# A change to a kernel

A Trainium2 kernel in Tile. Each change is traced through the code before it is run; then its result is given, and at the end why.

## The inputs

From the reference program:

~~~python
D_MODEL = 1024
BATCH = 1
SEQ = 2048
DEPTH = 1
MIX_WIDTH = D_MODEL
ATTN_WIDTH = MIX_WIDTH // 2
SGU_WIDTH = MIX_WIDTH - ATTN_WIDTH
HEAD_DIM = 64
N_Q_HEADS = ATTN_WIDTH // HEAD_DIM
N_KV_HEADS = 2
Q_PER_KV = N_Q_HEADS // N_KV_HEADS
KV_WIDTH = N_KV_HEADS * HEAD_DIM
WINDOW = 128
BLOCK = 128
ROPE_THETA = 500000.0
ROT_DIM = HEAD_DIM // 4
SGU_CHUNK = 128
N_SGU_GROUPS = 4
SGU_GROUP_DIM = SGU_WIDTH // N_SGU_GROUPS
D_FF = -(-8 * D_MODEL // (3 * 256)) * 256
IN_WIDTH = ATTN_WIDTH + 2 * KV_WIDTH + 2 * SGU_WIDTH
LN_EPS = 1e-5
ALPHA = (2.0 * DEPTH) ** 0.25
BETA = (8.0 * DEPTH) ** -0.25
kernel_name = "hybrid_swa_sink_gmlp_deepnorm_block"
_drawn_inputs = setup_inputs
def setup_inputs(seed: int = 0) -> dict:
    key = jax.random.key(seed)
    ks = jax.random.split(key, 24)
    f32 = jnp.float32
    L = DEPTH
    def nrm(k, shape, scale):
        return jax.random.normal(k, shape, f32) * scale
    x = jax.random.normal(ks[0], (BATCH, SEQ, D_MODEL), f32)
    positions = jnp.broadcast_to(jnp.arange(SEQ, dtype=jnp.int32)[None, :], (BATCH, SEQ))
    col_scale = jnp.concatenate([
        jnp.ones((ATTN_WIDTH + KV_WIDTH,), f32),
        jnp.full((KV_WIDTH,), BETA, f32),
        jnp.full((2 * SGU_WIDTH,), BETA, f32)])
    w_in = nrm(ks[1], (L, D_MODEL, IN_WIDTH), D_MODEL ** -0.5) * col_scale
    return {
        "x": x,
        "positions": positions,
        "ln_in_g": 1.0 + nrm(ks[2], (D_MODEL,), 0.02),
        "ln_in_b": nrm(ks[3], (D_MODEL,), 0.02),
        "w_in": w_in,
        "b_in": nrm(ks[4], (L, IN_WIDTH), 0.02),
        "attn_sinks": nrm(ks[5], (L, N_Q_HEADS), 0.5),
        "sgu_ln_g": 1.0 + nrm(ks[6], (L, SGU_WIDTH), 0.02),
        "sgu_ln_b": nrm(ks[7], (L, SGU_WIDTH), 0.02),
        "sgu_w": nrm(ks[8], (L, N_SGU_GROUPS, SGU_CHUNK, SGU_CHUNK), 0.5 * SGU_CHUNK ** -0.5),
        "sgu_b": 1.0 + nrm(ks[9], (L, N_SGU_GROUPS, SGU_CHUNK), 0.1),
        "w_out": nrm(ks[10], (L, MIX_WIDTH, D_MODEL), BETA * MIX_WIDTH ** -0.5),
        "b_out": nrm(ks[11], (L, D_MODEL), 0.02),
        "ln_mix_g": 1.0 + nrm(ks[12], (L, D_MODEL), 0.02),
        "ln_mix_b": nrm(ks[13], (L, D_MODEL), 0.02),
        "w_gate": nrm(ks[14], (L, D_MODEL, D_FF), BETA * D_MODEL ** -0.5),
        "w_up": nrm(ks[15], (L, D_MODEL, D_FF), BETA * D_MODEL ** -0.5),
        "w_down": nrm(ks[16], (L, D_FF, D_MODEL), BETA * D_FF ** -0.5),
        "ln_ffn_g": 1.0 + nrm(ks[17], (L, D_MODEL), 0.02),
        "ln_ffn_b": nrm(ks[18], (L, D_MODEL), 0.02),
    }
def setup_inputs(seed=0):
    import zlib
    import numpy as np
    out = dict(_drawn_inputs(seed))
    spreads = {}
    factors = {'ln_in_g': 2.76,
     'ln_in_b': 2.896,
     'b_in': 6.45,
     'attn_sinks': 64.0,
     'sgu_ln_g': 64.0,
     'sgu_ln_b': 64.0,
     'sgu_b': 4.612,
     'b_out': 11.341,
     'ln_mix_g': 7.935,
     'ln_mix_b': 7.599,
     'ln_ffn_g': 8.228,
     'ln_ffn_b': 8.338}
    for name, (base, spread) in spreads.items():
        noise = np.random.default_rng([zlib.crc32(name.encode()), seed]).standard_normal(out[name].shape)
        drawn = base * np.exp(spread * noise) if base else spread * noise
        out[name] = __import__('jax').numpy.asarray(drawn.astype(out[name].dtype))
    for name, factor in factors.items():
        out[name] = (out[name] * factor).astype(out[name].dtype)
    return out
~~~

## The kernel

This version passes the check below. Parts that the changes do not touch are left out, as marked.

~~~python
from contextlib import ExitStack
import concourse.bass as bass
import concourse.tile as tile
from concourse import mybir
from concourse.masks import make_identity
from concourse._compat import with_exitstack
F32 = mybir.dt.float32
F32R = mybir.dt.float32r
I32 = mybir.dt.int32
U32 = mybir.dt.uint32
AF = mybir.ActivationFunctionType
ALU = mybir.AluOpType
PSUM = bass.MemoryType.PSUM
MAN = {mybir.EngineType.Pool}
DRAM = bass.MemoryType.DRAM
P = 128
S = 2048
D = 1024
NT = S // P
KT = D // P
NQ = 8
NKV = 2
G = NQ // NKV
HD = 64
ROT = 16
HALF = ROT // 2
ATTN = 512
QKV = 768
SGW = 512
NH = SGW // P
DFF = 2816
NF = DFF // P
ALPHA = 2.0 ** 0.25
EPS = 1e-5
NEG = -1e30
SCALE = HD ** -0.5
HTOK = S // 2
HTT = HTOK // P
THETA = 500000.0
GROUPS = ((0, 6), (6, 8), (14, 8))
PI_SAFE = 3.1415925
HALF_PI = 1.5707963267948966
INV_2PI = 0.15915494309189535
MAGIC = 12582912.0
def f32b(ap):
    return ap.bitcast(F32)
def two_pi_parts():
    import math
    from fractions import Fraction
    rest = Fraction("6.283185307179586476925286766559005768394")
    parts = []
    for _ in range(3):
        m, e = math.frexp(float(rest))
        q = Fraction(math.floor(m * 2 ** 11)) * Fraction(2) ** (e - 11)
        parts.append(float(q))
        rest -= q
    return parts + [float(rest)]
@with_exitstack
def hybrid_block(ctx, tc, x, pos, ln_col, ln_in_g, ln_in_b, wqkv, wsu, wsv, b_qkv, b_su, b_sv, sinks,
# ... lines 60 to 62 left out
    V, A, PL, PE, SP = nc.vector, nc.scalar, nc.gpsimd, nc.tensor, nc.sync
    def pool(stack, name, bufs, **kw):
        return stack.enter_context(tc.tile_pool(name=name, bufs=bufs, reuse_waits="tile", **kw))
    dram = pool(ctx, "dram", 1, space=DRAM)
    mixd = [[dram.tile([P, NH, P], F32, name=f"mix_{i}_{j}") for j in range(2)] for i in range(NT)]
    hTd = [dram.tile([P, 2, KT, 2, P], F32, name=f"hTd_{i}") for i in range(NT // 2)]
    t2d = dram.tile([P, 4, 512], F32, name="t2d")
    hd = [dram.tile([P, D], F32, name=f"hd_{i}") for i in range(NT)]
    vd_ = [dram.tile([P, SGW], F32, name=f"vd_{i}") for i in range(NT)]
    zd = [dram.tile([P, D], F32, name=f"zd_{i}") for i in range(NT)]
    h2d = [dram.tile([P, D], F32, name=f"h2d_{i}") for i in range(NT)]
    h2T = [dram.tile([P, KT, 512], F32, name=f"h2T_{i}") for i in range(NT // 4)]
    aD = [[dram.tile([P, n, HTOK], F32, name=f"aD_{f}_{h}") for h in range(2)] for f, n in GROUPS]
    tD = {nm: dram.tile([P, 4, n, 512], F32, name=f"tD_{nm}")
          for nm, n in [("h0", 4)] + [(f"d{g}", GROUPS[g][1] // 2) for g in range(len(GROUPS))]}
    accd = [[dram.tile([P, D], F32, name=f"accd_{g}_{i}") for i in range(NT)]
            for g in range(len(GROUPS) - 1)]
    fpos = {f0 + e: (g, e) for g, (f0, n) in enumerate(GROUPS) for e in range(n)}
    base = pool(ctx, "base", 1)
    small = pool(ctx, "small", 3)
    front = ExitStack()
    pst = ExitStack()
    bc = {q: pool(ctx, "bc_" + q, 1, side="right") for q in ("b22", "t3")}
    rawp = pool(front, "rawp", 4, side="right")
    bsvp = pool(front, "bsvp", 1, side="right")
    bsv = bsvp.tile([P, SGW], F32, name="bsv")
    wsp = bsvp.tile([P, NH, 2, P], F32R, name="wsp")
    ident = base.tile([P, P], F32, name="ident")
    make_identity(nc, ident)
    nhalf = base.tile([P, 1], F32, name="nhalf")
    V.memset(nhalf, -0.5)
    gcol = base.tile([P, NH], F32, name="gcol")
    bcol = base.tile([P, NH], F32, name="bcol")
    sucol = base.tile([P, NH], F32, name="sucol")
    mcol = base.tile([P, 2, KT], F32, name="mcol")
    lncol = base.tile([P, 2, KT], F32, name="lncol")
    xrs = base.tile([P, NT], F32, name="xrs")
    xnm = base.tile([P, NT], F32, name="xnm")
    def raw(name):
        return rawp.tile([P, D], F32, tag="raw", name=name)
    def bcast(row_ap, name, p=None, tag="cst"):
        t = (p or cst).tile([P, D], F32, tag=tag, name=name, **({"bufs": 1} if tag == "rq" else {}))
        SP.dma_start(t, row_ap.partition_broadcast(P))
        return t
    def moments(src, n=D, rs=None):
        c = n // 512
        st = small.tile([P, 2, 6], F32, tag="st", name="st")
        mv = small.tile([P, 2], F32, tag="mv", name="mv")
        ve = small.tile([P, 1], F32, tag="ve", name="ve")
        if rs is None:
            rs = small.tile([P, 1], F32, tag="rs", name="rs")
        for j in range(c):
            V.bn_stats(st[:, j, :], src[:, j * 512:(j + 1) * 512])
        V.bn_aggr(mv, st[:, :c, :])
        V.tensor_scalar(ve, mv[:, 1:2], EPS, None, ALU.add)
        PL.tensor_tensor(rs, ve, nhalf, ALU.pow)
        return mv[:, 0:1], rs
    def normalize(dst, src, n=D):
        mu, rs = moments(src, n)
        V.tensor_scalar(dst, src, mu, rs, ALU.subtract, ALU.mult)
    def x_stats(src, i):
        return moments(src, rs=xrs[:, i:i + 1])[0]
    def x_moments(src, i, mu=None):
        if mu is None:
            mu = x_stats(src, i)
        V.tensor_scalar(xnm[:, i:i + 1], mu, xrs[:, i:i + 1], -1.0, ALU.mult, ALU.mult)
    def x_normalize(t, i, eng=None):
        if eng is A:
            A.activation(t, t, AF.Identity, bias=xnm[:, i:i + 1], scale=xrs[:, i:i + 1])
        else:
            (eng or PL).tensor_scalar(t, t, xrs[:, i:i + 1], xnm[:, i:i + 1], ALU.mult, ALU.add)
    def affine(dst, z, g, b, eng=None):
        (eng or PL).tensor_tensor(dst, z, g, ALU.mult)
        (eng or PL).tensor_tensor(dst, dst, b, ALU.add)
    def ln_fused(dst, src, g, b, parts, store):
        mu, rs = moments(src)
        w = D // parts
        for j in range(parts):
            cs = slice(j * w, (j + 1) * w)
            V.scalar_tensor_tensor(dst[:, cs], src[:, cs], mu, g[:, cs], ALU.subtract, ALU.mult)
            V.scalar_tensor_tensor(dst[:, cs], dst[:, cs], rs, b[:, cs], ALU.mult, ALU.add)
            store(cs)
    def split_w(dst_hi, dst_lo, src, hi_eng, lo_eng):
        if hi_eng is A:
            A.activation(dst_hi, src, AF.Copy)
        else:
            hi_eng.tensor_copy(dst_hi, src)
        lo_eng.tensor_tensor(dst_lo, src, f32b(dst_hi), ALU.subtract)
    ps2 = pool(pst, "ps2", 2, space=PSUM)
    ps1 = pool(pst, "ps1", 4, space=PSUM)
    a1 = ExitStack()
    a1w = ExitStack()
    wqp = pool(a1w, "wqp", 1, side="right")
    cst = pool(a1w, "cst", 2, side="right")
    c1 = pool(a1, "c1", 1)
    wk = pool(a1, "wk", 2)
    xt = {}
    def load_x(i):
        t = raw(f"x{i}")
        SP.dma_start(t, x[i * P:(i + 1) * P, :])
        xt[i] = t
    posi = c1.tile([P, NT], I32, name="posi")
    load_x(0)
    load_x(1)
    SP.dma_start(lncol, ln_col)
    SP.dma_start(posi, pos)
    hT = {}
    def x_pair(m, between=None):
        for e in range(2):
            hT[2 * m + e] = wk.tile([P, 2, KT, P], F32R, tag="hT", bufs=3, name=f"hT{2 * m + e}")
        for c in range(2):
            if between and c:
                between()
            ps = ps2.tile([P, 2, 4, P], F32, tag="two", name=f"pst{m}_{c}")
            ks = slice(4 * c, 4 * c + 4)
            for k in range(4):
                for e in range(2):
                    PE.transpose(ps[:, e, k], xt[2 * m + e][:, (4 * c + k) * P:(4 * c + k + 1) * P],
                                 ident)
            for k in range(4):
                kk = 4 * c + k
                A.activation(ps[:, :, k], ps[:, :, k], AF.Identity, bias=lncol[:, 1, kk:kk + 1],
                             scale=lncol[:, 0, kk:kk + 1])
            for e in range(2):
                t = hT[2 * m + e]
                A.activation(t[:, 0, ks], ps[:, e], AF.Copy)
                V.tensor_tensor(t[:, 1, ks], ps[:, e], f32b(t[:, 0, ks]), ALU.subtract)
        for e in range(2):
            SP.dma_start(hTd[m][:, :, :, e, :], f32b(hT[2 * m + e]))
    def x_gain(i):
        t = xt.pop(i)
        PL.tensor_tensor(t, t, g_in, ALU.mult)
        PL.tensor_tensor(t, t, bo, ALU.add)
        SP.dma_start(hd[i], t)
    wq = [wqp.tile([P, 2, QKV], F32R, name=f"wq{k}") for k in range(KT)]
    rwq = {}
    def load_wq(k):
        tag, bufs = (("pT", 2), ("pT", 2), ("hl", 2), ("hl", 2), ("qs", 2), ("qs", 2),
                     ("qT", 1), ("hT", 3))[k]
        rwq[k] = wk.tile([P, QKV], F32, tag=tag, bufs=bufs, name=f"rq{k}")
        SP.dma_start(rwq[k], wqkv[:, k, :])
    def split_wq(k, eng=None):
        split_w(wq[k][:, 0, :], wq[k][:, 1, :], rwq[k], eng or A, V)
    for k in range(KT):
        load_wq(k)
    load_x(2)
    load_x(3)
    bqkv = c1.tile([P, QKV], F32, name="bqkv")
    SP.dma_start(bqkv, b_qkv.partition_broadcast(P))
    sink = c1.tile([P, NQ], F32, name="sink")
    SP.dma_start(sink, sinks.partition_broadcast(P))
    nsink = c1.tile([P, NQ], F32, name="nsink")
    g_in = bcast(ln_in_g, "g_in")
    bo = bcast(ln_in_b, "bo")
    bot = bcast(b_out, "bot", wk, "rq")
    SP.dma_start(bsv, b_sv.partition_broadcast(P))
    SP.dma_start(sucol, b_su)
    SP.dma_start(gcol, sgu_g)
    SP.dma_start(bcol, sgu_b)
    SP.dma_start(mcol, mix_col)
    cos2 = c1.tile([P, NT, 2, HALF], F32, name="cos2")
    sin2 = c1.tile([P, NT, 2, HALF], F32, name="sin2")
    def rotary():
        inv = c1.tile([P, HALF], F32, name="inv")
        for j in range(HALF):
            PL.memset(inv[:, j:j + 1], THETA ** (-2.0 * j / ROT))
        posf = c1.tile([P, NT], F32, name="posf")
        V.tensor_copy(posf, posi)
        ang = c1.tile([P, NT, HALF], F32, name="ang")
        V.tensor_tensor(ang, posf.unsqueeze(2).broadcast_to([P, NT, HALF]),
                        inv.unsqueeze(1).broadcast_to([P, NT, HALF]), ALU.mult)
        kk = c1.tile([P, NT, HALF], F32, name="kk")
        kh = c1.tile([P, NT, HALF], F32R, name="kh")
        kl = c1.tile([P, NT, HALF], F32, name="kl")
        parts = two_pi_parts()
        for r in range(2):
            if r:
                yield
            V.tensor_scalar(kk, ang, INV_2PI, MAGIC, ALU.mult, ALU.add)
            V.tensor_scalar(kk, kk, -MAGIC, None, ALU.add)
            if r == 0:
                V.tensor_copy(kh, kk)
                V.tensor_tensor(kl, kk, f32b(kh), ALU.subtract)
            for j, c in enumerate(parts):
                if r == 0 and j < 3:
                    V.scalar_tensor_tensor(ang, f32b(kh), -c, ang, ALU.mult, ALU.add)
                    V.scalar_tensor_tensor(ang, kl, -c, ang, ALU.mult, ALU.add)
                else:
                    V.scalar_tensor_tensor(ang, kk, -c, ang, ALU.mult, ALU.add)
        V.tensor_scalar(ang, ang, PI_SAFE, -PI_SAFE, ALU.min, ALU.max)
        yield
        A.activation(sin2[:, :, 1, :], ang, AF.Sin)
        A.activation(kk, ang, AF.Abs)
        V.tensor_scalar(kk, kk, -1.0, HALF_PI, ALU.mult, ALU.add)
        A.activation(cos2[:, :, 0, :], kk, AF.Sin)
        V.tensor_copy(cos2[:, :, 1, :], cos2[:, :, 0, :])
        V.tensor_scalar(sin2[:, :, 0, :], sin2[:, :, 1, :], -1.0, None, ALU.mult)
    def res_bias():
        V.scalar_tensor_tensor(bo, bot, 1.0 / ALPHA, bo, ALU.mult, ALU.add)
    def qbias():
        V.tensor_scalar(nsink, sink, -1.0, None, ALU.mult)
    curm = c1.tile([P, P], F32, name="curm")
    PL.memset(curm, 1.0)
    PL.affine_select(curm, curm, pattern=[[-1, P]], compare_op=ALU.is_ge, fill=0.0,
                     base=0, channel_multiplier=1)
    curb = curm.bitcast(U32).unsqueeze(1).broadcast_to([P, G, P])
    kT = c1.tile([P, NKV, 2, 3, P], F32R, name="kT")
    vd, vf = {}, {}
    qTt = {}
    pproj = {}
    def inproj(i, c0, c1_, nm):
        ps = ps1.tile([P, 512], F32, tag="one", name=f"p{nm}{i}")
        t = hT[i]
        for k in range(KT):
            for n, (a, b) in enumerate(((0, 0), (0, 1), (1, 0))):
                PE.matmul(ps[:, :c1_ - c0], t[:, a, k, :], wq[k][:, b, c0:c1_],
                          start=(k == 0 and n == 0), stop=(k == KT - 1 and n == 2))
        pproj[i, nm] = ps
    qks = {}
    NR = NQ + 2 * NKV
    def kv_post(i):
        ps = pproj.pop((i, "kv"))
        t = wk.tile([P, NR * HD + P], F32, tag="qs", name=f"qkv{i}")
        kk = [v_.rearrange("p (g d) -> p g d", g=NKV).unsqueeze(2).broadcast_to([P, NKV, 2, HD])
              for v_ in (ps[:, :P], bqkv[:, ATTN:ATTN + P])]
        V.tensor_tensor(t[:, ATTN:NR * HD].rearrange("p (g e d) -> p g e d", g=NKV, e=2), *kk,
                        ALU.add)
        V.tensor_tensor(t[:, NR * HD:], ps[:, P:2 * P], bqkv[:, ATTN + P:], ALU.add)
        qks[i] = t
    def v_post(i):
        v = qks[i][:, NR * HD:]
        t = wk.tile([P, 2, NKV, 2, HD], F32R, tag="vd", bufs=3, name=f"vd{i}")
        src = [v]
        if i:
            dv = wk.tile([P, P], F32, tag="dv", bufs=1, name=f"dv{i}")
            V.tensor_tensor(dv, v, vf.pop(i - 1), ALU.subtract)
            src.append(dv)
        vf[i] = v
        for c, v_ in enumerate(src):
            v_ = v_.rearrange("p (g d) -> p g d", g=NKV)
            A.activation(t[:, c, :, 0], v_, AF.Copy)
            V.tensor_tensor(t[:, c, :, 1], v_, f32b(t[:, c, :, 0]), ALU.subtract)
        vd[i] = t
    def q_post(i):
        ps = pproj.pop((i, "q"))
        t = qks[i]
        V.tensor_tensor(t[:, :ATTN], ps, bqkv[:, :ATTN], ALU.add)
        rot = t[:, :NR * HD].rearrange("p (h d) -> p h d", d=HD)[:, :, :ROT]
        rot = rot.rearrange("p h (a b) -> p h a b", a=2)
        t1 = wk.tile([P, NR, 2, HALF], F32, tag="rt1q", bufs=1, name=f"rt1_{i}")
        t2 = wk.tile([P, NR, 2, HALF], F32, tag="rt2q", bufs=1, name=f"rt2_{i}")
        cb = cos2[:, i].unsqueeze(1).broadcast_to([P, NR, 2, HALF])
        sb = sin2[:, i].unsqueeze(1).broadcast_to([P, NR, 2, HALF])
        V.tensor_tensor(t1, rot, cb, ALU.mult)
        V.tensor_tensor(t2, rot[:, :, ::-1, :], sb, ALU.mult)
        V.tensor_tensor(rot, t1, t2, ALU.add)
    def k_transpose(i):
        pk = ps1.tile([P, 512], F32, tag="one", name=f"pk{i}")[:, :NKV * P]
        for g in range(NKV):
            c = (NQ + 2 * g) * HD
            PE.transpose(pk[:, g * P:(g + 1) * P], qks[i][:, c:c + P], ident)
        pk = pk.rearrange("p (g t) -> p g t", g=NKV)
        r = i % 3
        A.activation(kT[:, :, 0, r, :], pk, AF.Copy)
        V.tensor_tensor(kT[:, :, 1, r, :], pk, f32b(kT[:, :, 0, r, :]), ALU.subtract)
    def q_transpose(i):
        pq = ps1.tile([P, 512], F32, tag="one", name=f"pq{i}")
        for j in range(NQ // 2):
            PE.transpose(pq[:, j * P:(j + 1) * P], qks[i][:, j * P:(j + 1) * P], ident)
        qks.pop(i)
        qT = wk.tile([P, 2, NQ // 2, P], F32R, tag="qT", bufs=1, name=f"qT{i}")
        own = [slice(e * HD, (e + 1) * HD) for e in range(2)]
        his = [qT[own[e], e].rearrange("p h t -> p (h t)") for e in range(2)]
        for e in range(2):
            A.activation(his[e], pq[own[e]], AF.Copy)
        for e in range(2):
            V.tensor_tensor(qT[own[1 - e], e].rearrange("p h t -> p (h t)"), pq[own[e]],
                            f32b(his[e]), ALU.subtract)
        qTt[i] = qT
    pr = {}
    def scores(i):
        qT = qTt.pop(i)
        r = i % 3
        blocks = slice(r, r + 1) if i == 0 else (slice(0, 3, 2) if r == 0 else slice(r - 1, r + 1))
        cur = 1 if r or i == 0 else 0
        mx = wk.tile([P, NQ], F32, tag="mx", name=f"mx{i}")
        nm = wk.tile([P, NQ], F32, tag="nm", name=f"nm{i}")
        sm = wk.tile([P, NQ], F32, tag="sm", name=f"sm{i}")
        es = wk.tile([P, NQ], F32, tag="es", name=f"es{i}")
        pbs = []
        for g in range(NKV):
            ps = ps2.tile([P, G, 2, P], F32, tag="two", name=f"ps{i}_{g}")
            pb = wk.tile([P, G, P], F32, tag="pb", bufs=3, name=f"pb{i}_{g}")
            for j in range(G):
                for a in range(2):
                    PE.matmul(ps[:, j, 1:] if i == 0 else ps[:, j], qT[:, j % 2, (g * G + j) // 2, :],
                              kT[:, g, a, blocks], start=(a == 0), stop=(a == 1))
            if i == 0:
                PL.memset(pb, NEG)
            else:
                A.activation(pb, ps[:, :, 1 - cur], AF.Copy)
            V.copy_predicated(pb, curb, ps[:, :, cur])
            gs = slice(g * G, (g + 1) * G)
            V.tensor_reduce(mx[:, gs], pb, op=ALU.max, axis=mybir.AxisListType.X)
            pbs.append(pb)
        V.scalar_tensor_tensor(nm, mx, -SCALE, nsink, ALU.mult, ALU.min)
        V.tensor_tensor(es, sink, nm, ALU.add)
        for h in range(NQ):
            pb = pbs[h // G][:, h % G, :]
            A.activation(pb, pb, AF.Exp, bias=nm[:, h:h + 1], scale=SCALE,
                         accum_out=sm[:, h:h + 1])
        A.activation(es, es, AF.Exp)
        pr[i] = (pbs, sm, es)
    def softmax(i):
        pbs, sm, es = pr[i]
        V.tensor_tensor(sm, sm, es, ALU.add)
        V.reciprocal(sm, sm)
        for g, pb in enumerate(pbs):
            gs = slice(g * G, (g + 1) * G)
            PL.tensor_tensor(pb, pb, sm[:, gs].unsqueeze(2).broadcast_to([P, G, P]), ALU.mult)
    pT = {}
    def p_transpose(i):
        for g, pb in enumerate(pr.pop(i)[0]):
            ps = ps1.tile([P, G * P], F32, tag="one", name=f"pt{i}_{g}")
            for j in range(G):
                PE.transpose(ps[:, j * P:(j + 1) * P], pb[:, j, :], ident)
            hl = wk.tile([P, 2, G * P], F32R, tag="hl", name=f"hl{i}_{g}")
            A.activation(hl[:, 0], ps, AF.Copy)
            V.tensor_tensor(hl[:, 1], ps, f32b(hl[:, 0]), ALU.subtract)
            t = wk.tile([P, 2, G * P], F32R, tag="pT", name=f"pT{i}_{g}")
            PL.affine_select(t.rearrange("p a (j t) -> p (a j) t", j=G),
                             f32b(hl).rearrange("p a (j t) -> p (a j) t", j=G),
                             pattern=[[0, 2 * G], [1, P]], compare_op=ALU.is_ge, fill=0.0,
                             base=0, channel_multiplier=-1)
            pT[i, g] = (hl, t)
    ats = {}
    def pv(i, g):
        if g == 0:
            ats[i] = wk.tile([P, NH, P], F32, tag="at", name=f"at{i}")
        at = ats[i]
        t = pT.pop((i, g))
        po = ps1.tile([P, G * P], F32, tag="one", name=f"po{i}_{g}")
# ... lines 405 to 411 left out
        lo = wk.tile([HD, G * P], F32, tag="plo", name=f"plo{i}_{g}")
        A.activation(lo, po[HD:P, :], AF.Copy)
        V.tensor_tensor(at[g * HD:(g + 1) * HD].rearrange("p k t -> p (k t)"), po[0:HD, :], lo,
                        ALU.add)
        if g == NKV - 1:
            SP.dma_start(mixd[i][0], ats.pop(i))
    wsvt = [bc[q].tile([P, 2, 4, SGW], F32R, tag="b", name=f"wsv_{q}") for q in ("b22", "t3")]
    wsv_t = [wsvt[k // 4][:, :, k % 4, :] for k in range(KT)]
    rsv = {}
    def load_wsv(j):
        rsv[j] = wk.tile([P, 2, SGW], F32, tag="pT" if j < 2 else "hl", name=f"rsv{j}")
        SP.dma_start(rsv[j], wsv[:, 2 * j:2 * j + 2, :])
    def split_wsv(j):
        t = wsvt[j // 2][:, :, 2 * (j % 2):2 * (j % 2) + 2]
        split_w(t[:, 0], t[:, 1], rsv.pop(j), A, V)
    GT = 2
    NG = NT // GT
    hTg = {}
    sgp = []
    def load_hT(gi):
        t = sgp[gi > 0 and gi % 2 == 0].tile([P, 2, KT, GT * P], F32R, name=f"hTg{gi}", tag="hTg")
        PL.dma_start(t, hTd[gi].rearrange("p a k e t -> p a k (e t)"))
        for i in range(gi * GT, (gi + 1) * GT):
            if i > 3:
                zf[i] = sgp[1].tile([P, SGW], F32, tag="zf", bufs=4, name=f"zf{i}")
                SP.dma_start(zf[i], vd_[i])
        hTg[gi] = t
    def load_h0(e):
        hT[NT + e] = wk.tile([P, 2, KT, P], F32R, tag="hT", bufs=3, name=f"h0_{e}")
        PL.dma_start(hT[NT + e], hTd[e // 2][:, :, :, e % 2, :])
    zf = {}
    rsu = []
    def load_rsu():
        for j in range(4):
            t = (sgp[0].tile([P, 2, SGW], F32, tag="rsu", name=f"rsu{j}") if j % 2 else
                 wk.tile([P, 2, SGW], F32, tag="rq", bufs=1, name=f"rsu{j}"))
            rsu.append(t)
            SP.dma_start(t, wsu[:, 2 * j:2 * j + 2, :])
    rwst = []
    def load_ws():
        rws = raw("rws").rearrange("p (a h t) -> p a h t", a=2, h=NH)
        SP.dma_start(rws[:, 0], wsT)
        SP.dma_start(rws[:, 1], bs.partition_broadcast(P))
        PL.affine_select(rws[:, 0], rws[:, 0], pattern=[[0, NH], [1, P]], compare_op=ALU.is_ge,
                         fill=0.0, base=0, channel_multiplier=-1)
        split_w(wsp[:, :, 0], wsp[:, :, 1], rws[:, 0], V, V)
        rwst.append(rws)
    wsu_t = []
    def load_wsu():
        for k in range(KT):
            t = sgp[0].tile([P, 2, SGW], F32R, tag=f"wsu{k}", name=f"wsu{k}")
            split_w(t[:, 0, :], t[:, 1, :], rsu[k // 2][:, k % 2, :], A, V)
            wsu_t.append(t)
    zz = {}
    pvs = {}
    def sgu_v_mm(i):
        t = hT.pop(NT + i if i < 4 else i)
        pv_ = ps1.tile([P, SGW], F32, tag="one", name=f"psv{i}")
        for k in range(KT):
            for n, (a, b) in enumerate(((0, 0), (0, 1), (1, 0))):
                PE.matmul(pv_, t[:, a, k, :], wsv_t[k][:, b, :],
                          start=(k == 0 and n == 0), stop=(k == KT - 1 and n == 2))
        pvs[i] = pv_
    def sgu_v_post(i):
        gv = (sgp[1].tile([P, SGW], F32, tag="zf", bufs=4, name=f"gv{i}") if 1 < i < 4 else
              wk.tile([P, SGW], F32, tag="gv", name=f"gv{i}"))
        V.tensor_tensor(gv, pvs.pop(i), bsv, ALU.add)
        A.activation(gv, gv, AF.Gelu)
        normalize(gv, gv, SGW)
        if i < 4:
            z_split(i, gv)
        else:
            SP.dma_start(vd_[i], gv)
    def z_split(i, src):
        if i < 2:
            z = rawp.tile([P, 2, SGW], F32R, tag="raw", name=f"z{i}")
        else:
            z = sgp[1].tile([P, 2, SGW], F32R, tag="z", bufs=2, name=f"z{i}")
        split_w(z[:, 0, :], z[:, 1, :], src, A, V)
        zz[i] = z
    uu = {}
    def sgu_u(gi, hh):
        t = hTg[gi] if hh == 0 else hTg.pop(gi)
        if gi == 0 and hh == 0:
            uu[gi] = raw("u0").rearrange("p (h t) -> p h t", h=NH)
        elif hh == 0:
            uu[gi] = up.tile([P, NH, GT * P], F32, tag="u", name=f"u{gi}")
        u = uu[gi]
        pu = ps1.tile([P, 2, GT * P], F32, tag="one", name=f"pu{gi}_{hh}")
        for j in range(2):
            h = 2 * hh + j
            hs = slice(h * P, (h + 1) * P)
            for k in range(KT):
                for n, (a, b) in enumerate(((0, 0), (1, 0), (0, 1))):
                    PE.matmul(pu[:, j, :], wsu_t[k][:, a, hs], t[:, b, k, :],
                              start=(k == 0 and n == 0), stop=(k == KT - 1 and n == 2))
        for j in range(2):
            h = 2 * hh + j
            A.activation(u[:, h, :], pu[:, j, :], AF.Gelu, bias=sucol[:, h:h + 1])
    def sgu_mix(gi):
        sg = up.tile([P, NH, GT, P], F32, tag="sg", name=f"sg{gi}")
        zs_ = [zz.pop(gi * GT + e) for e in range(GT)]
        for hh in range(NH // 2):
            pm = ps2.tile([P, 2, GT, 2, P], F32, tag="two", name=f"pm{gi}_{hh}")
            for j in range(2):
                h = 2 * hh + j
                hs = slice(h * P, (h + 1) * P)
                for e in range(GT):
                    for a in range(2):
                        PE.matmul(pm[:, j, e].rearrange("p b t -> p (b t)"), zs_[e][:, a, hs],
                                  wsp[:, h].rearrange("p b t -> p (b t)"),
                                  start=(a == 0), stop=(a == 1))
            for b in range(2):
                for j in range(2):
                    h = 2 * hh + j
                    o = sg[:, h] if b else cc[:, h, :].unsqueeze(1).broadcast_to([P, GT, P])
                    V.scalar_tensor_tensor(sg[:, h], pm[:, j, :, b, :], gcol[:, h:h + 1], o,
                                           ALU.mult, ALU.add)
        return sg
    def sgu_gate(gi, sg):
        s2 = sg.rearrange("p h e t -> p h (e t)")
        V.tensor_tensor(s2, s2, uu[gi], ALU.mult)
        for e in range(GT):
            PL.dma_start(mixd[gi * GT + e][1], sg[:, :, e, :])
    REST = (4, 6, 8, 10)
    KVC = (ATTN, QKV, "kv")
    QC = (0, ATTN, "q")
    a1m = ExitStack()
    a1m.enter_context(tc.manual_schedule(engines=MAN))
    a1s = ExitStack()
    a1s.enter_context(tc.manual_schedule(engines={mybir.EngineType.Activation,
                                                  mybir.EngineType.DVE}))
    mu0 = x_stats(xt[0], 0)
    mu1 = x_stats(xt[1], 1)
    x_moments(None, 0, mu0)
    x_normalize(xt[0], 0, A)
    x_moments(None, 1, mu1)
    x_normalize(xt[1], 1, V)
    split_wq(0)
    split_wq(1)
    split_wq(2, PL)
    split_wq(3, PL)
    def more_wq():
        split_wq(4, PL)
        split_wq(5, PL)
    x_pair(0, more_wq)
    split_wq(6)
    split_wq(7)
    for j in range(4):
        load_wsv(j)
    load_x(4)
    load_x(5)
    inproj(0, *KVC)
    inproj(0, *QC)
    mu2 = x_stats(xt[2], 2)
    mu3 = x_stats(xt[3], 3)
    x_moments(None, 2, mu2)
    x_normalize(xt[2], 2, A)
    x_moments(None, 3, mu3)
    x_normalize(xt[3], 3, V)
    inproj(1, *KVC)
    inproj(1, *QC)
    rt_ = rotary()
    next(rt_)
    x_pair(1, lambda: next(rt_))
    for _ in rt_:
        pass
    qbias()
    kv_post(0)
    v_post(0)
    q_post(0)
    k_transpose(0)
    q_transpose(0)
    kv_post(1)
    v_post(1)
    q_post(1)
    x_moments(xt[4], 4)
    x_moments(xt[5], 5)
    res_bias()
    for j in range(4):
        split_wsv(j)
    a1s.close()
    for i in range(4):
        xt.pop(i)
    x_normalize(xt[4], 4)
    for i in range(NT):
        if i + 3 == NT:
            load_h0(0)
        if i in REST:
            load_x(REST.index(i))
        scores(i)
        if i + 2 < NT:
            inproj(i + 2, *KVC)
        if i + 1 < NT:
            k_transpose(i + 1)
            q_transpose(i + 1)
        if i + 2 < NT:
            kv_post(i + 2)
            inproj(i + 2, *QC)
            softmax(i)
            q_post(i + 2)
        if i % 2 and i + 3 < NT:
            x_pair((i + 3) // 2)
        if 3 < i + 2 < NT:
            sgu_v_mm(i + 2)
        if i + 3 == NT:
            load_h0(1)
            a1w.close()
            a2w = ExitStack()
            sgp.append(pool(a2w, "sgr", 1, side="right"))
        if i + 2 == NT:
            load_rsu()
            load_hT(0)
            load_ws()
            sgu_v_mm(0)
            softmax(i)
        if i + 1 == NT:
            load_h0(2)
            sgu_v_post(0)
            sgu_v_mm(1)
            softmax(i)
            pv(i - 1, 0)
            pv(i - 1, 1)
            load_wsu()
            sgu_u(0, 0)
        if 0 < i and i + 5 < NT:
            x_moments(xt[i + 5], i + 5)
        p_transpose(i)
        if 0 < i < NT - 1:
            pv(i - 1, 0)
            pv(i - 1, 1)
        if i + 2 < NT:
            v_post(i + 2)
        if 3 < i + 2 < NT:
            sgu_v_post(i + 2)
        if i + 5 < NT:
            x_normalize(xt[i + 5], i + 5)
        if i % 2 and i + 3 < NT:
            x_gain(i + 3)
            x_gain(i + 4)
        if i in REST:
            e = REST.index(i)
            x_normalize(xt[e], e)
            x_gain(e)
        if i + 6 < NT:
            load_x(i + 6)
    load_h0(3)
    sgu_v_post(1)
    sgu_u(0, 1)
    sgu_v_mm(2)
    pv(NT - 1, 0)
    pv(NT - 1, 1)
    sgu_v_mm(3)
    a1.close()
    bc.update({q: pool(ctx, "bc_" + q, 1) for q in ("b11", "t1", "t2")})
    a2 = ExitStack()
    sgp.append(pool(a2, "sgl", 1))
    c2 = pool(a2, "c2", 1)
    up = pool(a2, "up", 2)
    cc = c2.tile([P, NH, P], F32, name="cc")
    def sgu_bias():
        rws = rwst[0]
        ones = c2.tile([P, P], F32, name="ones")
        V.memset(ones, 1.0)
        prs = ps1.tile([P, 512], F32, tag="one", name="prs")
        PE.matmul(prs, ones, rws[:, 0].rearrange("p h t -> p (h t)"), start=True, stop=True)
        for h in range(NH):
            V.scalar_tensor_tensor(cc[:, h, :], prs[:, h * P:(h + 1) * P], bcol[:, h:h + 1],
                                   rws[:, 1, h, :], ALU.mult, ALU.add)
    def wo_quarter(q, k0, n):
        kk, c = {"b11": (0, 0), "b12": (0, 1), "b21": (1, 0), "b22": (1, 1)}[q]
        r0 = (4 * kk + k0) * P
        return w_out[r0:r0 + n * P, c * 512:(c + 1) * 512].rearrange("(k p) c -> p k c", p=P)
    wo_t = {}
    def wo_early(k0):
        r = {}
        for q in ("b11", "b12", "b22"):
            r[q] = raw(f"rwo{q}{k0}").rearrange("p (k c) -> p k c", k=2)
            SP.dma_start(r[q], wo_quarter(q, k0, 2))
        for nm, d, a, b in (("b11", "b11", None, None), ("t1", "b11", "b12", "b11"),
                            ("t2", "b11", "b22", "b11"), ("t3", "b12", "b22", "b12"),
                            ("b22", "b22", None, None)):
            if a:
                V.tensor_tensor(r[d], r[a], r[b], ALU.subtract)
            if k0 == 0:
                wo_t[nm] = bc[nm].tile([P, 2, 4, 512], F32R, tag="b", name=f"{nm}t_o")
            t = wo_t[nm][:, :, k0:k0 + 2]
            split_w(t[:, 0], t[:, 1], r[d], A, V)
            if nm == "t2":
# ... lines 701 to 733 left out
    CHAIN = (("a11", "X", True), ("s1", "Z", True), ("s2", "X", False), ("s4", "Z", False),
             ("s3", "X", False), ("a12", "Y", True), ("a22", "X", False))
    TQ = ("t1", "t3", "t2", "t4")
    BOF = {"a11": "b11", "s1": "t1", "s2": "t2", "a12": "b21", "s3": "t3", "s4": "b22",
           "a22": "t4"}
    def raw8(name):
        return rp.tile([P, 2 * D], F32, tag="raw8", name=name)
    def split2(t, src, sl=None):
        hi, lo = (t[:, 0], t[:, 1]) if sl is None else (t[:, 0, sl], t[:, 1, sl])
        A.activation(hi, src, AF.Copy)
        V.tensor_tensor(lo, src, f32b(hi), ALU.subtract)
    class Left:
        def __init__(self, name, blocks, nk):
            self.name, self.b, self.nk, self.t, self.f = name, blocks, nk, {}, {}
        def temp(self, nm):
            t = st.tile([P, 4, P], F32, tag="s", name=f"{nm}_{self.name}")
            self.f[nm] = t[:, :self.nk, :]
            return self.f[nm]
        def make(self, p):
# ... lines 753 to 771 left out
            t = wr.tile([P, 2, 4, P], F32R, tag="w", name=f"w{p}_{self.name}")
            split2(t, s, slice(0, self.nk))
            self.t[p] = t
    class Right:
        def __init__(self, name, load, nk, pre=False):
            self.name, self.load, self.nk, self.t, self.r = name, load, nk, {}, {}
            self.pre = pre
        def get(self, q):
            if q not in self.r:
                t = raw8(f"{q}_{self.name}").rearrange("p (k t) -> p k t", k=4)[:, :self.nk, :]
                if q in TQ:
                    SP.dma_start(t, tD[self.name][:, TQ.index(q)])
                else:
                    self.load(q, t)
                self.r[q] = t
            return self.r[q]
        def fetch(self):
            for q in ("b11", "t1", "t2") if self.pre else ("b11", "b12", "b22"):
                self.get(q)
        def halves(self):
            return [slice(k, min(k + 2, self.nk)) for k in range(0, self.nk, 2)]
        def split(self, nm, src):
            t = bc[nm].tile([P, 2, 4, 512], F32R, tag="b", name=f"{nm}t_{self.name}")
            for ks in self.halves():
                A.activation(t[:, 0, ks], src[:, ks], AF.Copy)
                V.tensor_tensor(t[:, 1, ks], src[:, ks], f32b(t[:, 0, ks]), ALU.subtract)
            self.t[nm] = t
        def diff(self, dst, a, b):
            for ks in self.halves():
                V.tensor_tensor(dst[:, ks], a[:, ks], b[:, ks], ALU.subtract)
        def make(self, p):
            q, r = BOF[p], self.r
# ... lines 804 to 838 left out
    def combine(nm, load, k):
        t = raw8(f"tc_{nm}_{k}").rearrange("p (q t) -> p q t", q=4)
        for n, q in enumerate(("b11", "b12", "b22", "b21")):
            load(q, t[:, n:n + 1], slice(k, k + 1))
        V.tensor_tensor(t[:, 0], t[:, 1], t[:, 0], ALU.subtract)
        V.tensor_tensor(t[:, 1], t[:, 2], t[:, 1], ALU.subtract)
        V.tensor_tensor(t[:, 2], t[:, 2], t[:, 0], ALU.subtract)
        V.tensor_tensor(t[:, 3], t[:, 3], t[:, 2], ALU.subtract)
        PL.dma_start(tD[nm][:, :, k, :], t)
    def unit(name, nk, left, right, hooks, after=None):
        bank = {}
        for n, (p, x_, first) in enumerate(CHAIN):
            if first:
                bank[x_] = psf.tile([P, 512], F32, tag="f", name=f"{x_}_{name}")
# ... lines 853 to 861 left out
    def load_m(j):
        t = raw8(f"rm{j}").rearrange("p (e a c) -> p e a c", e=2, a=2)
        for e in range(2):
            for a in range(2):
                SP.dma_start(t[:, e, a], mixd[2 * j + e][a].rearrange("p k t -> p (k t)"))
        v = t.rearrange("p e a (k t) -> p e a k t", k=4)
        return Left(f"o{j}", (v[:, 0, 0], v[:, 0, 1], v[:, 1, 0], v[:, 1, 1]), 4)
    def o_right():
        r = Right("o", lambda q, t: SP.dma_start(t, wo_quarter(q, 0, 4)), 4)
        r.t.update(wo_t)
        r.get("b21")
        r.r["t2"] = raw8("t2_o").rearrange("p (k t) -> p k t", k=4)
        SP.dma_start(r.r["t2"], t2d)
        return r
    hacc, zs = {}, {}
    def load_h(j):
        hacc[j] = []
        for e in range(2):
            t = ot.tile([P, D], F32, tag="o", name=f"hb{j}_{e}")
            SP.dma_start(t, hd[2 * j + e])
            hacc[j].append(t)
    def add_block(ac, seen, first, e, c, ps):
        s = ac[e][:, c * 512:(c + 1) * 512]
        if first and (e, c) not in seen:
            V.scalar_tensor_tensor(s, s, ALPHA, ps, ALU.mult, ALU.add)
        else:
            V.tensor_tensor(s, ps, s, ALU.add)
        seen.add((e, c))
    def block_hooks(ac, first, done):
        seen = set()
        def add(e, c, ps):
            add_block(ac, seen, first, e, c, ps)
        def y(ps):
            add(0, 0, ps)
            done(0)
        def x4(ps):
            add(1, 0, ps)
            done(1)
        return {"a11": lambda ps: add(0, 0, ps), "s1": lambda ps: add(1, 1, ps),
                "s2": lambda ps: add(0, 1, ps), "s4": lambda ps: add(0, 1, ps),
                "s3": lambda ps: add(1, 1, ps), "a12": y, "a22": x4}
    def o_hooks(j):
        ac = hacc.pop(j)
        def done(e):
            i = 2 * j + e
            mu, rs = moments(ac[e])
            nmr = small.tile([P, 1], F32, tag="nmr", name=f"nmr{i}")
            V.tensor_scalar(nmr, mu, rs, -1.0, ALU.mult, ALU.mult)
            A.activation(ac[e], ac[e], AF.Identity, bias=nmr, scale=rs)
            PL.dma_start(zd[i], ac[e])
            zs[i] = ac[e]
        return block_hooks(ac, True, done)
    def z_transpose(i):
        z = zs.pop(i)
        for j in range(2):
            ps = psf.tile([P, 512], F32, tag="f", name=f"ph{i}_{j}")
            tr = trp.tile([P, 4, P], F32, tag="tr", name=f"tr{i}_{j}")
# ... lines 919 to 926 left out
    def z_affine(i):
        t = ot.tile([P, D], F32, tag="o", name=f"za{i}")
        SP.dma_start(t, zd[i])
        affine(t, t, fg[0], fg[1])
        PL.dma_start(h2d[i], t)
    def load_w(h, f):
        t = raw8(f"rw{h}_{f}").rearrange("p (a c) -> p a c", a=2)
        SP.dma_start(t[:, 0], w_gate[f])
        SP.dma_start(t[:, 1], w_up[f])
        v = t.rearrange("p a (b k c) -> p a b k c", b=2, k=4)
        return Left(f"{h}_{f}", (v[:, 0, 0], v[:, 0, 1], v[:, 1, 0], v[:, 1, 1]), 4)
    def h_load(h):
        def load(q, t, ks=slice(0, 4)):
            c, kk = {"b11": (0, 0), "b12": (1, 0), "b21": (0, 1), "b22": (1, 1)}[q]
            SP.dma_start(t, h2T[2 * h + c][:, 4 * kk + ks.start:4 * kk + ks.stop, :])
        return load
    def h_right(h):
        return Right(f"h{h}", h_load(h), 4, h == 0)
    def gu_hooks(h, f):
        v = {}
        def keep(nm, ps):
            if nm != "x2":
                t = ot.tile([P, 2, 512], F32, tag="o", name=f"{nm}_{h}_{f}")
                v[nm] = t[:, 0]
                if nm == "x1":
                    v["x2"], v["o"] = t[:, 1], t
            A.activation(v[nm], ps, AF.Copy)
        def add(nm, ps):
            V.tensor_tensor(v[nm], ps, v[nm], ALU.add)
        def y(ps):
            add("x1", ps)
            A.activation(v["x1"], v["x1"], AF.Silu)
        def z2(ps):
            add("x2", ps)
            A.activation(v["x2"], v["x2"], AF.Silu)
        def x3(ps):
            add("z1", ps)
            V.tensor_tensor(v["x2"], v["z1"], v["x2"], ALU.mult)
        def x4(ps):
            V.tensor_tensor(v["x1"], ps, v["x1"], ALU.mult)
            g, e = fpos[f]
            PL.dma_start(aD[g][h][:, e, :], v["o"].rearrange("p a t -> p (a t)"))
        return {"a11": lambda ps: keep("x1", ps), "s1": lambda ps: keep("z1", ps),
                "s2": lambda ps: keep("x2", ps), "a12": y, "s3": x3, "s4": z2, "a22": x4}
    def load_a(g, j):
        nk = GROUPS[g][1] // 2
        t = raw8(f"ra{g}_{j}").rearrange("p (e t) -> p e t", e=8)[:, :2 * nk]
        SP.dma_start(t, aD[g][j // 4][:, :, (j % 4) * 256:(j % 4 + 1) * 256])
        return Left(f"d{g}_{j}", (t[:, :nk, :P], t[:, nk:, :P], t[:, :nk, P:], t[:, nk:, P:]), nk)
    def d_load(g):
        f0, n = GROUPS[g]
        nk = n // 2
        def load(q, t, ks=slice(0, nk)):
            kk, c = {"b11": (0, 0), "b12": (0, 1), "b21": (1, 0), "b22": (1, 1)}[q]
            SP.dma_start(t, w_down[f0 + kk * nk + ks.start:f0 + kk * nk + ks.stop, :,
                                   c * 512:(c + 1) * 512].rearrange("f p c -> p f c"))
        return load
    def d_right(g):
        return Right(f"d{g}", d_load(g), GROUPS[g][1] // 2, True)
    dacc = {}
    def load_acc(g, j):
        dacc[g, j] = []
        for e in range(2):
            t = ot.tile([P, D], F32, tag="o", name=f"da{g}_{j}_{e}")
            SP.dma_start(t, (h2d if g == 0 else accd[g - 1])[2 * j + e])
            dacc[g, j].append(t)
    def d_hooks(g, j):
        ac = dacc.pop((g, j))
        def done(e):
            i = 2 * j + e
            if g + 1 < len(GROUPS):
                PL.dma_start(accd[g][i], ac[e])
            else:
                last = i == NT - 1
                ln_fused(ac[e], ac[e], fg[0], fg[1], 2 if last else 1,
                         lambda cs: PL.dma_start(out[i * P:(i + 1) * P, cs], ac[e][:, cs]))
        return block_hooks(ac, g == 0, done)
    units = [("o", 0, j) for j in range(NT // 2)]
    units += [("g", h, f) for h in range(2) for f in range(NF)]
    units += [("d", g, j) for g in range(len(GROUPS)) for j in range(NT // 2)]
    def load_left(u):
        return {"o": lambda _, j: load_m(j), "g": load_w, "d": load_a}[u[0]](*u[1:])
    def load_right(u):
        return {"o": lambda _: o_right(), "g": h_right, "d": d_right}[u[0]](u[1])
    def load_out(u):
        if u[0] == "o":
            load_h(u[2])
        elif u[0] == "d":
            load_acc(*u[1:])
    ORDER = [p for p, _, _ in CHAIN]
# ... lines 1017 to 1028 left out
    for n, u in enumerate(units):
# ... lines 1030 to 1036 left out
        def after(p):
            if not last:
                lefts[n + 1].make(p)
            if new:
                rights[n + 1].make(p)
            if u in forms and p in ("s2", "a12"):
                for nm, k in forms[u][p == "a12":][:1]:
                    combine(nm, h_load(0) if nm == "h0" else d_load(int(nm[1])), k)
            if 0 < n <= NT // 2 and p in ("s4", "a12"):
                z_transpose(2 * (n - 1) + (p == "a12"))
# ... lines 1047 to 1054 left out
        if not last:
            load_out(units[n + 1])
        hooks = {"o": lambda _, j: o_hooks(j), "g": gu_hooks, "d": d_hooks}[u[0]](*u[1:])
        nk = GROUPS[u[1]][1] // 2 if u[0] == "d" else 4
        unit("_".join(str(x_) for x_ in u), nk, lefts.pop(n), rights.pop(n), hooks, after)
        if n + 2 < len(units):
            lefts[n + 2] = load_left(units[n + 2])
def kernel(**inputs):
# ... lines 1063 to 1065 left out
    def arr(n):
        return np.asarray(inputs[n])
    def kp(w):
        return w.reshape(KT, P, -1).transpose(1, 0, 2)
# ... lines 1070 to 1073 left out
    data = {
        "x": arr("x")[0],
        "pos": arr("positions").reshape(NT, P).T,
        "ln_col": np.stack([arr("ln_in_g").reshape(KT, P).T, arr("ln_in_b").reshape(KT, P).T], 1),
        "ln_in_g": arr("ln_in_g"),
# ... lines 1079 to 1104 left out
    for name, a in data.items():
        a = np.ascontiguousarray(a)
        arrays[f"in_{name}"] = a
        args.append(nc.dram_tensor(f"in_{name}", a.shape, mybir.dt.from_np(a.dtype),
                                   kind="ExternalInput").ap())
    args.append(nc.dram_tensor("out_0", (S, D), F32, kind="ExternalOutput").ap())
# ... lines 1111 to 1115 left out
~~~

## The check

Each version is built for the chip and then run in the instruction-level simulator with its race detector on. The run must end, and the outputs must be finite and agree with the reference within bounds. A version can fail by a data race, a semaphore race, a deadlock, NaN or inf, wrong values, a read of memory that it has not written, or a refusal by the build. The simulator fills memory that was never written with NaN and refuses most reads of bytes that still belong to an earlier tile. Tile gives a tile its slot at its first write; tiles of one tag take their slots in the order in which the code first writes them, while other ready work may be reordered; a deadlock over slots is found when the kernel is built.

## Change 1, to the kernel above

~~~diff
--- before.py
+++ after.py
@@ -162,10 +162,10 @@
         SP.dma_start(t, x[i * P:(i + 1) * P, :])
         xt[i] = t
     posi = c1.tile([P, NT], I32, name="posi")
+    SP.dma_start(posi, pos)
     load_x(0)
     load_x(1)
     SP.dma_start(lncol, ln_col)
-    SP.dma_start(posi, pos)
     hT = {}
     def x_pair(m, between=None):
         for e in range(2):
@@ -184,8 +184,9 @@
                 A.activation(ps[:, :, k], ps[:, :, k], AF.Identity, bias=lncol[:, 1, kk:kk + 1],
                              scale=lncol[:, 0, kk:kk + 1])
             for e in range(2):
+                A.activation(hT[2 * m + e][:, 0, ks], ps[:, e], AF.Copy)
+            for e in range(2):
                 t = hT[2 * m + e]
-                A.activation(t[:, 0, ks], ps[:, e], AF.Copy)
                 V.tensor_tensor(t[:, 1, ks], ps[:, e], f32b(t[:, 0, ks]), ALU.subtract)
         for e in range(2):
             SP.dma_start(hTd[m][:, :, :, e, :], f32b(hT[2 * m + e]))
@@ -236,13 +237,12 @@
         kl = c1.tile([P, NT, HALF], F32, name="kl")
         parts = two_pi_parts()
         for r in range(2):
-            if r:
-                yield
             V.tensor_scalar(kk, ang, INV_2PI, MAGIC, ALU.mult, ALU.add)
             V.tensor_scalar(kk, kk, -MAGIC, None, ALU.add)
             if r == 0:
                 V.tensor_copy(kh, kk)
                 V.tensor_tensor(kl, kk, f32b(kh), ALU.subtract)
+                yield
             for j, c in enumerate(parts):
                 if r == 0 and j < 3:
                     V.scalar_tensor_tensor(ang, f32b(kh), -c, ang, ALU.mult, ALU.add)
@@ -307,6 +307,8 @@
         ps = pproj.pop((i, "q"))
         t = qks[i]
         V.tensor_tensor(t[:, :ATTN], ps, bqkv[:, :ATTN], ALU.add)
+    def q_rot(i):
+        t = qks[i]
         rot = t[:, :NR * HD].rearrange("p (h d) -> p h d", d=HD)[:, :, :ROT]
         rot = rot.rearrange("p h (a b) -> p h a b", a=2)
         t1 = wk.tile([P, NR, 2, HALF], F32, tag="rt1q", bufs=1, name=f"rt1_{i}")
@@ -541,6 +543,8 @@
     a1s = ExitStack()
     a1s.enter_context(tc.manual_schedule(engines={mybir.EngineType.Activation,
                                                   mybir.EngineType.DVE}))
+    rt_ = rotary()
+    next(rt_)
     mu0 = x_stats(xt[0], 0)
     mu1 = x_stats(xt[1], 1)
     x_moments(None, 0, mu0)
@@ -555,41 +559,52 @@
         split_wq(4, PL)
         split_wq(5, PL)
     x_pair(0, more_wq)
-    split_wq(6)
-    split_wq(7)
     for j in range(4):
         load_wsv(j)
     load_x(4)
     load_x(5)
+    mu2 = x_stats(xt[2], 2)
+    mu3 = x_stats(xt[3], 3)
+    split_wq(6)
+    split_wq(7)
     inproj(0, *KVC)
     inproj(0, *QC)
-    mu2 = x_stats(xt[2], 2)
-    mu3 = x_stats(xt[3], 3)
     x_moments(None, 2, mu2)
     x_normalize(xt[2], 2, A)
     x_moments(None, 3, mu3)
     x_normalize(xt[3], 3, V)
+    next(rt_)
+    def first_post():
+        kv_post(0)
+        q_post(0)
+        v_post(0)
+    x_pair(1, first_post)
     inproj(1, *KVC)
     inproj(1, *QC)
-    rt_ = rotary()
-    next(rt_)
-    x_pair(1, lambda: next(rt_))
+    inproj(2, *KVC)
+    inproj(2, *QC)
+    kv_post(1)
+    q_post(1)
     for _ in rt_:
         pass
     qbias()
-    kv_post(0)
-    v_post(0)
-    q_post(0)
+    q_rot(0)
     k_transpose(0)
     q_transpose(0)
-    kv_post(1)
     v_post(1)
-    q_post(1)
+    q_rot(1)
+    scores(0)
+    kv_post(2)
+    q_post(2)
+    k_transpose(1)
+    q_transpose(1)
     x_moments(xt[4], 4)
     x_moments(xt[5], 5)
-    res_bias()
+    softmax(0)
+    q_rot(2)
     for j in range(4):
         split_wsv(j)
+    res_bias()
     a1s.close()
     for i in range(4):
         xt.pop(i)
@@ -599,17 +614,19 @@
             load_h0(0)
         if i in REST:
             load_x(REST.index(i))
-        scores(i)
-        if i + 2 < NT:
-            inproj(i + 2, *KVC)
-        if i + 1 < NT:
-            k_transpose(i + 1)
-            q_transpose(i + 1)
-        if i + 2 < NT:
-            kv_post(i + 2)
-            inproj(i + 2, *QC)
-            softmax(i)
-            q_post(i + 2)
+        if i:
+            scores(i)
+            if i + 2 < NT:
+                inproj(i + 2, *KVC)
+            if i + 1 < NT:
+                k_transpose(i + 1)
+                q_transpose(i + 1)
+            if i + 2 < NT:
+                kv_post(i + 2)
+                inproj(i + 2, *QC)
+                softmax(i)
+                q_post(i + 2)
+                q_rot(i + 2)
         if i % 2 and i + 3 < NT:
             x_pair((i + 3) // 2)
         if 3 < i + 2 < NT:
~~~

### Trace

1. The hunks, in order.
 - The `posi` DMA moves ahead of `load_x(0)`; same tile, same source.
 - `x_pair`: both ACT hi writes of `hT` now precede both DVE lo writes (tag `hT`, PSUM tag `two`).
 - `rotary`: the first `yield` moves to just after `kl` in r=0.
 - `q_post` is split, and `q_rot` takes the rotation (tags `rt1q`, `rt2q`).
 - `rotary()` and its first `next` move ahead of `x_stats(xt[0], 0)`.
 - Prologue: `split_wq(6/7)` come after the stats of x2 and x3; `first_post` runs inside `x_pair(1)`; `inproj(1)` and `inproj(2)` follow `x_pair(1)`; `scores(0)`, the posts of block 2, the transposes of block 1 and `softmax(0)` enter the prologue; `res_bias` comes last.
 - Loop: the first half of the body sits under `if i:`, with `q_rot(i + 2)` added. Tags `one`, `two`, `qs`, `qT`, `pb` and `hT` see a new order.

2. `posi` and `rotary`. `posi` is written by its DMA before `V.tensor_copy(posf, posi)`, and `inv` by `PL.memset` before the product. Does the moved `yield` lose a stage? First `next`: r=0, `kk`, `kh`, `kl`. Second `next`: r=0 parts (j=3 reads `kk`, not yet changed), then r=1 recomputes `kk`, its four parts, the clamp, and the second `yield`. The `for` loop then does the Sin steps. These tiles have their own names in `c1` with one buffer, and nothing else writes them in between. The arithmetic sequence is the earlier one.

3. `x_pair` order. `ps` is [P,2,4,P] fp32, 4096 bytes, so e=0 and e=1 lie in separate 2 KiB banks. ACT may read e=1 while DVE reads e=0, and the Trainium skill's PSUM page says different banks do not collide. The lo write still reads `f32b(t[:, 0, ks])` after the ACT write of the same tile, with `t` rebound per e in the second loop. First writes stay even tile, then odd tile.

4. Can the `hT` tag (3 slots) block? Order: `rwq[7]`, hT0, hT1, hT2, hT3. hT2 takes `rwq[7]`'s slot, whose last reader is `split_wq(7)`, issued before `x_pair(1)`. hT3 needs hT0 free: its last readers are the `hTd` store and both `inproj(0)` calls. Those need all `wq[k]`, finished by `split_wq(6/7)`, which on ACT and DVE precede `x_pair(1)`. hT1 is still held until `inproj(1)`, but hT3 does not need it. At i=1 hT4 and hT5 need hT1 and hT2, freed by `inproj(1)` and `inproj(2)` in the prologue. At i=3, hT6 and hT7 need hT3 and hT4, whose last readers (`inproj(3)` at i=1, `sgu_v_mm(4)` at i=2) come earlier. The odd tile's ACT write never waits for the even tile's DVE write through a slot.

5. PSUM tag `one`, 4 slots. kv0, q0, kv1, q1 fill it. kv2 needs kv0 read by `kv_post(0)`, and q2 needs `q_post(0)`; both are in `first_post`, ahead of `inproj(1)`. Then pk0 needs `kv_post(1)` and pq0 needs `q_post(1)`, both on DVE before `k_transpose(0)`. At pk1, pk0 and pq0 have been evacuated or kv2 and q2 have been read by `kv_post(2)` and `q_post(2)`; those DVE reads precede `k_transpose(1)` under either choice of slot. No cycle follows.

6. PSUM tag `two`, 2 slots. The order is pst0_0, pst0_1, pst1_0, pst1_1, ps0_0, ps0_1. `first_post` sits between the evacuations of pst1_0 and the first write of pst1_1; does pst1_1 depend on it? It only needs pst0_1's slot, evacuated in `x_pair(0)`. `kv_post(0)` needs `inproj(0)`, which needs no `two` slot.

7. Tag `qs`, 2 slots, with an alias: `vf[i] = v` is a view of `qkv{i}`. Order: `rwq[4]`, `rwq[5]`, qkv0, qkv1, qkv2. `rwq[4/5]` are read by `more_wq` on Pool and DVE before `first_post`. qkv2 needs qkv0 free, and `v_post(1)` reads it through `vf.pop(0)`. Does `kv_post(2)` overtake that on in-order DVE? No: `v_post(1)` stands before `scores(0)`, and `kv_post(2)` after; `q_rot(0)`, `k_transpose(0)` and `q_transpose(0)` are earlier too. qkv3, at i=1, needs `v_post(2)`, which stays outside `if i:` and runs at i=0.

8. Names. `q_transpose(0)` pops `qks[0]` after `v_post(0)` and `q_rot(0)`. `q_transpose(1)` pops `qks[1]` after `v_post(1)` and `q_rot(1)`. `v_post(2)` reads `qks[2]` at i=0; the pop is at i=1. Are K columns rotated before they are transposed? `q_rot(0)` precedes `k_transpose(0)`, `q_rot(1)` precedes `k_transpose(1)`, and `q_rot(2)` precedes the i=1 transposes. `cos2`/`sin2` are complete from the drained generator. In the loop `q_rot(i + 2)` follows `q_post` directly, as one body did before; at i=13 this is block 15, the last.

9. `scores(0)` in the prologue. `nsink` comes from `qbias()` earlier, and `curm` from Pool earlier. Block 0 reads `kT` slot 0, written by `k_transpose(0)`; `k_transpose(1)` writes slot 1. qT has one buffer: `rwq[6]` is freed by `split_wq(6)`, and qT1 is written after the matmuls of `scores(0)`; qT2 comes at i=1 after `scores(1)`. `pb`, 3 slots: pb0_0, pb0_1, then pb1_0; pb1_1 waits for pb0_0, released by `p_transpose(0)` at i=0.

10. Does iteration 0 drop or repeat anything? Under `if i:` it skips scores(0), inproj(2), the transposes of 1, kv_post(2), softmax(0), q_post(2) and q_rot(2), each done exactly once in the prologue. `p_transpose(0)` pops `pr[0]`, which `softmax` only read. Blocks 14 and 15 keep their own `softmax(i)` calls.

11. Manual ACT and DVE order against Pool order. Pool: inv, the pow pairs, the `more_wq` copies, pow 2/3, the two `pb` memsets, pow 4/5, the `softmax(0)` product. DVE asks for them in the same sequence. `mv`, 3 slots: mv3 needs mv0, last read in `x_moments(None, 0, mu0)`. `load_x(4/5)` needs x0/x1, released by `x_pair(0)`. `rsv` in `pT`/`hl` needs `rwq[0..3]`, long split, and `split_wsv` still precedes `p_transpose(0)`. `res_bias` precedes the first `x_gain`, at i=1.

12. Weighing. No new tile, operand form or dtype appears, and omitted `unit`/`make` lines belong to later phases. The riskiest new access is qkv2 taking qkv0's slot while `vf[0]` lives there; `v_post(1)` ahead of `kv_post(2)` closes it. Next is hT3 against hT0, closed by `inproj(0)` before `x_pair(1)`. No fault was found, so the forecast is a pass.

Verdict before the run: it passes the check (chance of passing: 90 in 100).

### Result

The version passed the check.

## Why change 1 passed

A near version read memory that it had not written, or went out of bounds:

~~~text
RuntimeError: Attempt to read data for sbuf tensor wq6_273 (id: 26) accessed memory that's uninitialized
~~~

From that version to this one:

~~~diff
--- before.py
+++ after.py
@@ -564,10 +564,10 @@
     load_x(4)
     load_x(5)
-    inproj(0, *KVC)
-    inproj(0, *QC)
     mu2 = x_stats(xt[2], 2)
     mu3 = x_stats(xt[3], 3)
     split_wq(6)
     split_wq(7)
+    inproj(0, *KVC)
+    inproj(0, *QC)
     x_moments(None, 2, mu2)
     x_normalize(xt[2], 2, A)
~~~

`inproj(0, *KVC)` and `inproj(0, *QC)` run `for k in range(KT)` with `KT = D // P = 8`, so their matmuls read `wq[6][:, b, c0:c1_]` and `wq[7]`. The only writers of those tiles are `split_wq(6)` and `split_wq(7)`. The change moves both calls below the `load_wsv` loop, `load_x(4)`, `load_x(5)` and the statistics of x2 and x3. It stays correct because the two `inproj(0, ...)` calls still come after them, so each read follows its write in code order and can be made to wait for it.

In the near version both `inproj(0, ...)` calls stood above `mu2 = x_stats(xt[2], 2)`, and so above `split_wq(6)`. No earlier access had written `wq6`, so there was nothing for the read to wait for. The message names `wq6_273` as uninitialized; the reader is not named, likely the k=6 matmul of `inproj(0, *KVC)`. Tiles `wq[0]` to `wq[5]` were already split before or inside `x_pair(0, more_wq)`, which fits `wq6` being the first named.

The deciding rule, that a read must be written in the code after the write it consumes, rests on the code order and the message.

The trace in hindsight. Step 4 touched the deciding fact, saying `inproj(0)` needs "all `wq[k]`, finished by `split_wq(6/7)`", but only to free an `hT` slot. It never checked that the `inproj(0, ...)` calls come after the splits in the code, and step 12 ranked the `qkv2` slot as riskiest.

Step 11's list "Pool: inv, the pow pairs, the `more_wq` copies, pow 2/3" leaves out the Pool copies of `split_wq(2, PL)` and `split_wq(3, PL)`, which come between the first pow pair and `more_wq`. The order conclusion is unaffected.

The pass settles, for the simulator, the doubts over the `hT`, `qs`, `one` and `two` slots and the new ACT/DVE order; a chip run is not run. No verdict rested on left-out lines.

To carry over. When a change moves the splitting of weight tiles past other prologue work, check that every matmul loop reading those tiles, up to its last k, still comes after each tile's split in the code.
